# Reordering the sample-attention and index-score stages on the tensor engine: values products and mixing moved behind the next sequence's first matmuls

A Trainium2 kernel in raw Bass, reviewed for correctness before it was run.

## The reference

~~~python
import math
import jax, jax.numpy as jnp
from jax import lax
import numpy as np
D_MODEL = 2048
BATCH = 1
SEQ = 512
DEPTH = 2
DEC_BATCH = 8
DEC_SEQ = 4
PAST_LEN = 2048
PAGE_SIZE = 128
N_HEADS = 8
HEAD_DIM = 128
N_KV_HEADS = 2
ATT_W = N_HEADS * HEAD_DIM
KV_W = N_KV_HEADS * HEAD_DIM
N_IDX_HEADS = 16
IDX_DIM = 64
TOPK_MAX = 256
CONV_W = D_MODEL // 2
CONV_K = 31
ROPE_THETA = 500000.0
QBLOCK = 128
EPS = 1e-6
IN_WIDTHS = (ATT_W, KV_W, KV_W, N_IDX_HEADS * IDX_DIM, IDX_DIM, N_IDX_HEADS, ATT_W, 2 * CONV_W, CONV_W, 2 * D_MODEL)
N_IN = sum(IN_WIDTHS)
kernel_name = 'dsa_conformer_gated_hybrid_step'
F32 = jnp.float32
def rms_norm(x, g):
    xf = x.astype(F32)
    y = xf * lax.rsqrt(jnp.mean(xf * xf, axis=-1, keepdims=True) + EPS)
    return (y * g.astype(F32)).astype(x.dtype)
def layer_norm(x, g, b):
    xf = x.astype(F32)
    mu = jnp.mean(xf, axis=-1, keepdims=True)
    xc = xf - mu
    y = xc * lax.rsqrt(jnp.mean(xc * xc, axis=-1, keepdims=True) + EPS)
    return (y * g.astype(F32) + b.astype(F32)).astype(x.dtype)
def rope(x, pos):
    rd = x.shape[-1] // 4
    half = rd // 2
    inv = ROPE_THETA ** (-jnp.arange(half, dtype=F32) / half)
    ang = pos.astype(F32)[:, None] * inv[None, :]
    cos = jnp.cos(ang)[:, None, :]
    sin = jnp.sin(ang)[:, None, :]
    xf = x.astype(F32)
    x1 = xf[..., :half]
    x2 = xf[..., half:rd]
    out = jnp.concatenate([x1 * cos - x2 * sin, x2 * cos + x1 * sin, xf[..., rd:]], axis=-1)
    return out.astype(x.dtype)
def split_in(z):
    offs = []
    acc = 0
    for w in IN_WIDTHS[:-1]:
        acc += w
        offs.append(acc)
    return jnp.split(z, offs, axis=-1)
def dsa_attend(q, qi, wi, k, v, ki, q_pos, top_k):
    b, t = q.shape[:2]
    n_keys = k.shape[1]
    dots = jnp.einsum('bthd,bsd->bths', qi.astype(F32), ki.astype(F32)) * (IDX_DIM ** -0.5)
    score = jnp.einsum('bths,bth->bts', jax.nn.relu(dots), wi.astype(F32))
    visible = jnp.arange(n_keys, dtype=jnp.int32)[None, :] <= q_pos[:, None]
    score = jnp.where(visible[None], score, -jnp.inf)
    _, idx = lax.top_k(score, top_k)
    valid = idx <= q_pos[None, :, None]
    take = jax.vmap(lambda rows, ids: rows[ids])
    kg = take(k, idx).astype(F32)
    vg = take(v, idx).astype(F32)
    qg = q.astype(F32).reshape(b, t, N_KV_HEADS, N_HEADS // N_KV_HEADS, HEAD_DIM)
    s = jnp.einsum('btkgd,btnkd->btkgn', qg, kg) * (HEAD_DIM ** -0.5)
    s = jnp.where(valid[:, :, None, None, :], s, -jnp.inf)
    p = jax.nn.softmax(s, axis=-1)
    o = jnp.einsum('btkgn,btnkd->btkgd', p, vg)
    return o.reshape(b, t, ATT_W).astype(q.dtype)
def attend_blocked(q, qi, wi, k, v, ki, top_k):
    b, s = q.shape[:2]
    nb = s // QBLOCK
    def to_blocks(a):
        return jnp.moveaxis(a.reshape((b, nb, QBLOCK) + a.shape[2:]), 1, 0)
    starts = jnp.arange(nb, dtype=jnp.int32) * QBLOCK
    def one(args):
        qb, qib, wib, s0 = args
        pos = s0 + jnp.arange(QBLOCK, dtype=jnp.int32)
        return dsa_attend(qb, qib, wib, k, v, ki, pos, top_k)
    o = lax.map(one, (to_blocks(q), to_blocks(qi), to_blocks(wi), starts))
    return jnp.moveaxis(o, 0, 1).reshape(b, s, ATT_W)
def mixer_layer(x, c, q_pos, top_k, k_past, v_past, ki_past, conv_past,
                norm_g, w_ada, b_ada, w_in, q_norm_g, k_norm_g, idx_k_norm_g,
                conv_w, conv_b, conv_ln_g, conv_ln_b, w_attn_out, w_conv_out, w_out):
    b, t, _ = x.shape
    mod = jax.nn.silu(c) @ w_ada + b_ada
    shift, scale, gate = jnp.split(mod, 3, axis=-1)
    h = rms_norm(x, norm_g) * (1 + scale[:, None]) + shift[:, None]
    zq, zk, zv, zqi, zki, zwi, zga, zglu, zgc, zmerge = split_in(h @ w_in)
    q = rope(rms_norm(zq.reshape(b, t, N_HEADS, HEAD_DIM), q_norm_g), q_pos)
    k = rope(rms_norm(zk.reshape(b, t, N_KV_HEADS, HEAD_DIM), k_norm_g), q_pos)
    v = zv.reshape(b, t, N_KV_HEADS, HEAD_DIM)
    qi = rope(zqi.reshape(b, t, N_IDX_HEADS, IDX_DIM), q_pos)
    ki = rope(rms_norm(zki, idx_k_norm_g)[:, :, None], q_pos)[:, :, 0]
    wi = zwi * (N_IDX_HEADS ** -0.5)
    if k_past is None:
        attn = attend_blocked(q, qi, wi, k, v, ki, top_k)
    else:
        k_all = jnp.concatenate([k_past.astype(k.dtype), k], axis=1)
        v_all = jnp.concatenate([v_past.astype(v.dtype), v], axis=1)
        ki_all = jnp.concatenate([ki_past.astype(ki.dtype), ki], axis=1)
        attn = dsa_attend(q, qi, wi, k_all, v_all, ki_all, q_pos, top_k)
    y_att = (attn * jax.nn.silu(zga)) @ w_attn_out
    za, zb = jnp.split(zglu, 2, axis=-1)
    u = za * jax.nn.sigmoid(zb)
    if conv_past is None:
        conv_past = jnp.zeros((b, CONV_K - 1, CONV_W), u.dtype)
    conv_in = jnp.concatenate([conv_past.astype(u.dtype), u], axis=1)
    new_conv = conv_in[:, -(CONV_K - 1):]
    d = lax.conv_general_dilated(conv_in, conv_w[:, None, :].astype(u.dtype), window_strides=(1,),
                                 padding='VALID', dimension_numbers=('NWC', 'WIO', 'NWC'),
                                 feature_group_count=CONV_W) + conv_b
    d = layer_norm(d, conv_ln_g, conv_ln_b)
    y_conv = (jax.nn.silu(d) * jax.nn.silu(zgc)) @ w_conv_out
    g_att, g_conv = jnp.split(jax.nn.sigmoid(zmerge), 2, axis=-1)
    out = (g_att * y_att + g_conv * y_conv) @ w_out
    x = x + gate[:, None] * out
    return x, k, v, ki, new_conv
def setup_inputs(seed: int = 0) -> dict:
    key = jax.random.key(seed)
    ks = jax.random.split(key, 24)
    n_pages = PAST_LEN // PAGE_SIZE
    n_phys = (DEC_BATCH * n_pages * 5) // 4
    nrm = jax.random.normal
    page_table = jax.random.permutation(ks[8], n_phys)[:DEC_BATCH * n_pages].reshape(DEC_BATCH, n_pages).astype(jnp.int32)
    return {
        'x_prompt': nrm(ks[0], (BATCH, SEQ, D_MODEL), F32),
        'x_sample': nrm(ks[1], (DEC_BATCH, DEC_SEQ, D_MODEL), F32),
        'c_prompt': nrm(ks[2], (BATCH, D_MODEL), F32),
        'c_sample': nrm(ks[3], (DEC_BATCH, D_MODEL), F32),
        'cache_k': nrm(ks[4], (DEPTH, n_phys, PAGE_SIZE, N_KV_HEADS, HEAD_DIM), F32),
        'cache_v': nrm(ks[5], (DEPTH, n_phys, PAGE_SIZE, N_KV_HEADS, HEAD_DIM), F32),
        'cache_kidx': nrm(ks[6], (DEPTH, n_phys, PAGE_SIZE, IDX_DIM), F32),
        'state_conv': 0.5 * nrm(ks[7], (DEPTH, DEC_BATCH, CONV_K - 1, CONV_W), F32),
        'page_table': page_table,
        'norm_g': 1.0 + 0.02 * nrm(ks[9], (DEPTH, D_MODEL), F32),
        'w_ada': 0.5 * D_MODEL ** -0.5 * nrm(ks[10], (DEPTH, D_MODEL, 3 * D_MODEL), F32),
        'b_ada': 0.01 * nrm(ks[11], (DEPTH, 3 * D_MODEL), F32),
        'w_in': D_MODEL ** -0.5 * nrm(ks[12], (DEPTH, D_MODEL, N_IN), F32),
        'q_norm_g': 1.0 + 0.02 * nrm(ks[13], (DEPTH, HEAD_DIM), F32),
        'k_norm_g': 1.0 + 0.02 * nrm(ks[14], (DEPTH, HEAD_DIM), F32),
        'idx_k_norm_g': 1.0 + 0.02 * nrm(ks[15], (DEPTH, IDX_DIM), F32),
        'conv_w': CONV_K ** -0.5 * nrm(ks[16], (DEPTH, CONV_K, CONV_W), F32),
        'conv_b': 0.01 * nrm(ks[17], (DEPTH, CONV_W), F32),
        'conv_ln_g': 1.0 + 0.02 * nrm(ks[18], (DEPTH, CONV_W), F32),
        'conv_ln_b': 0.01 * nrm(ks[19], (DEPTH, CONV_W), F32),
        'w_attn_out': ATT_W ** -0.5 * nrm(ks[20], (DEPTH, ATT_W, D_MODEL), F32),
        'w_conv_out': CONV_W ** -0.5 * nrm(ks[21], (DEPTH, CONV_W, D_MODEL), F32),
        'w_out': D_MODEL ** -0.5 * nrm(ks[22], (DEPTH, D_MODEL, D_MODEL), F32),
    }
def reference(x_prompt, x_sample, c_prompt, c_sample, cache_k, cache_v, cache_kidx, state_conv, page_table,
              norm_g, w_ada, b_ada, w_in, q_norm_g, k_norm_g, idx_k_norm_g,
              conv_w, conv_b, conv_ln_g, conv_ln_b, w_attn_out, w_conv_out, w_out):
    seq = x_prompt.shape[1]
    dec_batch, dec_seq = x_sample.shape[:2]
    n_pages = page_table.shape[1]
    page = cache_k.shape[2]
    past_len = n_pages * page
    pos_p = jnp.arange(seq, dtype=jnp.int32)
    pos_s = past_len + jnp.arange(dec_seq, dtype=jnp.int32)
    topk_p = min(TOPK_MAX, seq // 4)
    topk_s = min(TOPK_MAX, (past_len + dec_seq) // 4)
    xp, xs = x_prompt, x_sample
    kps, vps, kips, cps, kss, vss, kiss, css = [], [], [], [], [], [], [], []
    for l in range(DEPTH):
        lp = (norm_g[l], w_ada[l], b_ada[l], w_in[l], q_norm_g[l], k_norm_g[l], idx_k_norm_g[l],
              conv_w[l], conv_b[l], conv_ln_g[l], conv_ln_b[l], w_attn_out[l], w_conv_out[l], w_out[l])
        xp, kp, vp, kip, cp = mixer_layer(xp, c_prompt, pos_p, topk_p, None, None, None, None, *lp)
        k_past = cache_k[l][page_table].reshape(dec_batch, past_len, N_KV_HEADS, HEAD_DIM)
        v_past = cache_v[l][page_table].reshape(dec_batch, past_len, N_KV_HEADS, HEAD_DIM)
        ki_past = cache_kidx[l][page_table].reshape(dec_batch, past_len, IDX_DIM)
        xs, ks_, vs_, kis_, cs_ = mixer_layer(xs, c_sample, pos_s, topk_s, k_past, v_past, ki_past, state_conv[l], *lp)
        kps.append(kp); vps.append(vp); kips.append(kip); cps.append(cp)
        kss.append(ks_); vss.append(vs_); kiss.append(kis_); css.append(cs_)
    return (xp, xs, jnp.stack(kps), jnp.stack(vps), jnp.stack(kips), jnp.stack(cps),
            jnp.stack(kss), jnp.stack(vss), jnp.stack(kiss), jnp.stack(css))
_drawn_inputs = setup_inputs
def setup_inputs(seed=0):
    import zlib
    import numpy as np
    out = dict(_drawn_inputs(seed))
    spreads = {}
    factors = {'cache_k': 4.664,
     'cache_v': 3.641,
     'cache_kidx': 3.973,
     'norm_g': 2.694,
     'b_ada': 3.951,
     'q_norm_g': 8.0,
     'k_norm_g': 2.905,
     'idx_k_norm_g': 2.765,
     'conv_b': 8.0,
     'conv_ln_g': 8.0,
     'conv_ln_b': 8.0}
    for name, (base, spread) in spreads.items():
        noise = np.random.default_rng([zlib.crc32(name.encode()), seed]).standard_normal(out[name].shape)
        drawn = base * np.exp(spread * noise) if base else spread * noise
        out[name] = __import__('jax').numpy.asarray(drawn.astype(out[name].dtype))
    for name, factor in factors.items():
        out[name] = (out[name] * factor).astype(out[name].dtype)
    return out
~~~

## The kernel before

This version passed the check below.

Parts that the change does not touch are left out, as marked.

~~~python
from contextlib import ExitStack
import concourse.bass as bass
from concourse import mybir
F32 = mybir.dt.float32
F32R = mybir.dt.float32r
I32 = mybir.dt.int32
ACT = mybir.ActivationFunctionType
ALU = mybir.AluOpType
AX_X = mybir.AxisListType.X
ds = bass.ds
P = 128
DEPTH, DM, SEQ, SEQS, STEPS = 2, 2048, 512, 8, 4
NS = SEQS * STEPS
TOK = SEQ + NS
HALF = TOK // 2
KT = DM // P
PAST, PAGE = 2048, 128
PAGES = PAST // PAGE
NKEY = PAST + STEPS
HEADS, HD, KVH, IH, ID = 8, 128, 2, 16, 64
GROUP = HEADS // KVH
ATT, KVW, CW_, TAPS = HEADS * HD, KVH * HD, DM // 2, 31
HIST = TAPS - 1
TOPK_P = min(256, SEQ // 4)
TOPK_S = min(256, NKEY // 4)
EPS = 1e-6
NEG = -3.0e38
BIG = 1.0e30
QT = SEQ // P
BLK = 32
CT_ = CW_ // P
C_Q = 0
C_K = C_Q + ATT
C_V = C_K + KVW
C_QI = C_V + KVW
C_KI = C_QI + IH * ID
C_WI = C_KI + ID
C_GA = C_WI + IH
C_GLU = C_GA + ATT
C_GC = C_GLU + 2 * CW_
C_MG = C_GC + CW_
N_KI, N_QI, N_K, N_V, N_Q, N_GLU, N_MA, N_GC, N_MB, N_GA, N_MG, N_OUT, NG = 0, 1, 5, 6, 7, 11, 19, 27, 31, 39, 43, 51, 59
SETS = 67
CHUNKS = DEPTH * NG * 4
R_NORM, R_BADA, R_QG, R_KG, R_IG, R_CB, R_LG, R_LB, N_PAR = 0, 16, 64, 65, 66, 67, 75, 83, 91
T_ID, T_ONE, T_ONE64, T_SWQ, T_SWI, T_TRI, T_TRIB, T_EXP = (P * i for i in range(8))
T_UMS = T_EXP + P
T_COMB = T_UMS + STEPS
T_ROWS = T_COMB + 9
N_CON = 1072
T_CQ, T_SQ, T_CI, T_SI = (N_CON + i * TOK for i in range(4))
T_MASK = N_CON + 4 * TOK
N_TAB = T_MASK + 2 * SEQS * NS
H_TOK = 5
H_DOTS = 8
H_QI = 41
H_KX = 68
H_KTAIL = H_KX + 32
H_SUM = 109
H_TOPP = 113
H_LP = 142
H_AS = 200
A_STEP = 6
H_COMB = H_AS + A_STEP * 7 + 10
def tables():
# ... lines 66 to 71 left out
    pos = np.concatenate([np.arange(SEQ), np.tile(PAST + np.arange(STEPS), SEQS)]).astype(np.float32)
# ... lines 73 to 118 left out
W_LANDED = []
# ... lines 120 to 125 left out
ADA_FIRST = 64
ADA_ALL = 192
ADA_IN_MG = 28
def ada_slot(d):
    if d < ADA_FIRST:
        return (d + 6) % 7
    x = d - ADA_FIRST
    return 4 + x % 3 if x < ADA_IN_MG else 4 + (x - ADA_IN_MG) % 8
def ada_sem(d):
    return ada_slot(d) % 8
def ada_landed_at(d):
    return 16 * sum(1 for x in range(d + 1) if ada_sem(x) == ada_sem(d))
def ada_before(d):
    return max([x + 1 for x in range(d) if ada_slot(x) == ada_slot(d)], default=0)
def ada_by(p):
    return ADA_ALL if p > 60 else ADA_FIRST + (p if p <= ADA_IN_MG else ADA_IN_MG + 23 * (p - ADA_IN_MG) // 8)
ADA_TAIL = range(ADA_ALL - 8, ADA_ALL)
def ada_range(n, i, half):
    p = 4 * (n - N_MG - 1) + i
    return range(ada_by(p), ada_by(p + 1)) if p >= 0 and half == 1 else range(0)
def ada_turns(n, i, half):
    p = 4 * (n - N_MG - 1) + i
    return [d // 4 for d in range(ada_by(p - 1), ada_by(p)) if d % 4 == 3] if p >= 1 and half == 1 else []
def ada_loads(n, i):
    p = 4 * (n - N_MG - 1) + i
    def begun(d):
        use = next(x for x in range(61) if d < ada_by(x + 1))
        return max(use - 2, 0, ADA_IN_MG if ada_slot(d) >= 7 else 0)
    return [d for d in range(ADA_FIRST, ADA_ALL) if begun(d) == p]
PACKS = [(u, 2, 2 * P) for u in range(8, 16, 2)] + [(u, 1, P * (u // 8 + 1)) for u in range(16, 32)]
PACK_OF = {u + x: y for y, (u, n, _) in enumerate(PACKS) for x in range(n)}
U0, UNITS = 8, 24
assert TOPK_P >= P
def ada_columns(e):
    l, g = divmod(e, 24)
    return (l, g // 2 + 8 * (g % 2)) if e < 16 else (l, g)
FIRST_TILES = {11: range(0, 3), 12: range(3, 6), 13: range(6, 8), 14: range(8, 10), 15: range(10, 12)}
LAST_TILES = range(12, 16)
def hs_made(l, k):
    return k // 4 + 1 if l == 0 else 2 * l + (3 if k == 0 else 4)
def h_made(l, k):
    return 20 * l + 5 * (k // 4) + k % 4 + 2
def taps_by(h):
    if h < H_DOTS:
        return 0
    if h < 40:
        return h - 7
    if h < 64:
        return 32 + 2 * (h - 39)
    return min(CT_ * TAPS, 82 + (27 * (h - 64) + 6) // 7)
def halves_p(h):
    return max(0, min(3 * 16, 16 * (h - H_TOPP + 1) // 9))
def halves_s(h):
    if h < H_LP + 28:
        return max(0, (4 * (h - H_LP + 2) + 2) // 3)
    return min(64, 40 + (5 * (h - H_LP - 27) + 3) // 4)
H_BIAS = next(h for h in range(256) if halves_s(h) == 64)
P_UNITS = [(qt, g, hp) for qt in range(QT) for g in range(KVH) for hp in range(2)]
def p_start(w):
    return H_LP + (w if w < 8 else 8 + 2 * (w - 8))
def p_part(l, w, part):
    return l * 24 + (w if w < 8 else 8 + 2 * (w - 8) + part)
def turn_at(b, j):
    return H_AS + A_STEP * b + (0, 1, 3, 4)[j]
def logits_at(b):
    return H_AS + A_STEP * b + 5
def ptail_at(b):
    return logits_at(b) + 1
def pturn_at(b):
    return logits_at(b) + 2
def values_at(b):
    return logits_at(b) + 3
def swaps(g):
    if g == N_V:
        return []
    if g < N_K:
        return [(a + 8 * s, a + 8 - 8 * s, 8) for a in (0, ID) for s in range(2)]
    return [(16 * s, 16 - 16 * s, 16) for s in range(2)]
def swap_landed(l, g, m):
    tiles = [x for x in range(N_GLU) if not (x == N_KI and m == 1)]
    return 16 * sum(len(swaps(x)) * (l + (x <= g)) for x in tiles)
def staged_at(n, i):
    x = 8 * (n - 1) + 2 * i
    return [divmod(y, PAGES) for y in (x, x + 1) if 0 <= x < SEQS * PAGES]
TT = [(0, P), (P, P), (2 * P, P), (3 * P, P), (SEQ, NS)]
QOFF = [0, P, 3 * P, 6 * P]
NPR = 10 * P
def trunk_kernel(nc, x_prompt, x_sample, c_prompt, c_sample, cache_k, cache_v, cache_kidx, state_conv, page_table,
                 norm_g, w_ada, b_ada, w_in, q_norm_g, k_norm_g, idx_k_norm_g, conv_w, conv_b, conv_ln_g, conv_ln_b,
                 w_attn_out, w_conv_out, w_out, table,
                 y_prompt, y_sample, k_prompt, v_prompt, ki_prompt, cv_prompt, k_sample, v_sample, ki_sample, cv_sample):
    n_phys = cache_k.shape[1]
    with ExitStack() as ctx:
        x_spill = nc.dram_tensor("x_spill", [P, KT, TOK], F32).ap()
        gate_spill = nc.dram_tensor("gate_spill", [P, 2 * KT, TOK], F32).ap()
        yc_spill = nc.dram_tensor("yc_spill", [P, CT_, TOK], F32).ap()
        kx_near = nc.dram_tensor("kx_near", [DEPTH, SEQS, PAGES, PAGE, ID], F32).ap()
        k_near = nc.dram_tensor("k_near", [DEPTH, SEQS, PAGES, PAGE, KVW], F32).ap()
        v_near = nc.dram_tensor("v_near", [DEPTH, SEQS, PAGES, PAGE, KVW], F32).ap()
        bias_spill = nc.dram_tensor("bias_spill", [NS, NKEY], F32).ap()
        def at(word, name, shape, dt=F32):
            assert word % 8 == 0
            with ExitStack() as area:
                if word:
                    area.enter_context(nc.sbuf_tensor(f"gap_{name}", [P, word], F32))
                return area.enter_context(nc.sbuf_tensor(name, shape, dt))
        act_hi = at(0, "act_hi", [P, KT, TOK], F32R)
        x_v = at(0, "x_v", [P, KT, TOK])
        act_lo = at(8704, "act_lo", [P, KT, TOK], F32R)
        raw = at(17408, "raw", [P, 4, 4, 256])
        w_hi_t = at(21504, "w_hi_t", [P, 2, 4, 256], F32R)
        w_lo_t = at(23552, "w_lo_t", [P, 2, 4, 256], F32R)
        con = at(25600, "con", [P, N_CON])
        mod = at(26672, "mod", [P, DEPTH, 48, 9])
        par = at(27536, "par", [P, DEPTH, N_PAR])
        cw = at(27720, "cw", [P, DEPTH, CT_, TAPS])
        c_pad = at(28216, "c_pad", [P, KT, 32])
        pages = at(28728, "pages", [1, SEQS * PAGES], I32)
        top8 = at(28856, "top8", [P, 8])
        peak_p = at(28864, "peak_p", [P, 2, 2])
        npeak_p = at(28872, "npeak_p", [P, 2, 2])
        sum_p = at(28880, "sum_p", [P, 2, 2])
        rsum_p = at(28888, "rsum_p", [P, 2, 2])
        eps = at(28896, "eps", [P, 1])
        C = 28904
        q_att = at(C, "q_att", [P, HEADS, TOK])
        k_new = at(C + 4352, "k_new", [P, KVH, TOK])
        v_tok = at(C + 5440, "v_tok", [P, 5, KVW])
        stage = at(C + 6720, "stage", [P, 8, TOK])
        gate = at(C + 6720, "gate", [P, 4, TOK])
        qi = at(C + 11072, "qi", [P, 8, TOK])
        ki_new = at(C + 15424, "ki_new", [P, TOK])
        wi_new = at(C + 15968, "wi_new", [IH, TOK])
        cs = at(C + 16512, "cs", [P, 4, TOK])
        mask_t = at(C + 18688, "mask_t", [P, 2, SEQS, NS])
        k_tok = at(C + 8896, "k_tok", [P, 5, KVW])
        ki_tok = at(C + 10176, "ki_tok", [P, 5, ID])
        wi_tok = at(C + 10496, "wi_tok", [P, QT, IH])
        mixw = at(C + 10560, "mixw", [P, 2, SEQS, NS])
        conv = at(C + 16512, "conv", [P, CT_ + 1, TOK])
# ... lines 266 to 330 left out
        acc = ctx.enter_context(nc.psum_tensor("acc", [P, 4, 512], F32))
        aux = ctx.enter_context(nc.psum_tensor("aux", [P, 4, 512], F32))
# ... lines 333 to 345 left out
        names = """w_landed0 w_landed1 w_landed2 w_landed3 w_hi w_lo w_used m0_done acc0_free acc1_free
# ... lines 347 to 356 left out
            k_landed0 k_landed1 k_landed2 k_turned k_cp_a k_cp_b logits_s brep_in0 brep_in1 sraw_done exp_s ps_ready pts_ps pts_done
            v_landed0 v_landed1 v_landed2 v_landed3 pv_s o_done peaks_ps peaks_done part_exp part_done part_ps w_done attn_ps ao_s
            ag_done split_hi split_lo gcv_in gat_in merged m_hi_done m_lo_done x_old_in0 x_old_in1 x_new_done
            kx_staged kv_staged y_turned y_stored0 y_stored1 dve""".split()
        sems = {n: ctx.enter_context(nc.semaphore(n)) for n in names}
        S = type("Sems", (), sems)
# ... lines 363 to 389 left out
        def _(sp):
# ... lines 391 to 519 left out
            def window(l, h):
# ... lines 521 to 539 left out
                for b in range(2, SEQS):
                    at_ = logits_at(b - 2) + 3
                    if h == at_ - at_ % 2:
                        load_bias(l, b)
# ... lines 544 to 547 left out
                for b in range(SEQS):
                    for j in range(4):
                        at_ = H_AS - 4 + j // 2 if b == 0 else values_at(b - 1) + 1 + j // 2
                        if h == at_ - at_ % 2:
                            load_v(l, b, j)
                at_ = logits_at(SEQS - 1) + 3
                if h == at_ - at_ % 2:
                    sp.wait_ge(S.yc_stored, 64 * (l + 1))
# ... lines 556 to 688 left out
        def _(act):
# ... lines 690 to 780 left out
            def window(l, h):
# ... lines 782 to 848 left out
                for b in range(SEQS):
                    for j in range(4):
                        if h == turn_at(b, j):
# ... lines 852 to 857 left out
                            act.activation(k_t[:, j, 0, :], aux[:, 0, :], ACT.Copy).then_inc(S.k_cp_a, 1)
                    if h == logits_at(b):
                        act.wait_ge(S.sraw_done, 8 * l + b + 1)
                        act.activation(probs_s[:, :], probs_s[:, :], ACT.Exp, bias=npeak_s[:, b:b + 1],
# ... lines 862 to 951 left out
        def _(pe):
# ... lines 953 to 1073 left out
            def dots_s(l, b):
# ... lines 1075 to 1081 left out
                last.then_inc(S.sdots_ready, 1)
            def mix_s(l, b):
                pe.wait_ge(S.srelu_done, 9 * l + b + 1)
                if b == 0:
# ... lines 1086 to 1089 left out
                        c, j = (f + p) % 2, 2 * f + p
                        last = pe.matmul(aux[32 * j:32 * j + 32, 3, :], mixw[64 * c:64 * c + 64, c, b, :], relu_s[64 * c:64 * c + 64, p, :],
                                         start=b == 0, stop=b == SEQS - 1)
                last.then_inc(S.mixed, 1)
            def dots_tail(l):
                pe.wait_ge(S.srelu_done, 9 * l + 8)
                pe.wait_ge(S.conv_s_done, 8 * l + 8)
                for b in range(SEQS):
                    last = pe.matmul(aux[0:64, 2, STEPS * b:STEPS * b + STEPS], qi_blk[0:64, b, :],
                                     ki_new[0:64, SEQ + STEPS * b:SEQ + STEPS * b + STEPS], start=True, stop=True)
                last.then_inc(S.sdots_ready, 1)
            def mix_tail(l):
                pe.wait_ge(S.srelu_done, 9 * l + 9)
                for b in range(SEQS):
                    last = pe.matmul(aux[0:NS, 2, 256:256 + STEPS], mixw[0:64, 0, b, :], relu_tail[:, STEPS * b:STEPS * b + STEPS],
                                     start=b == 0, stop=b == SEQS - 1)
                last.then_inc(S.mixed, 1)
            def logits_p(l, w):
                qt, g, hp = P_UNITS[w]
                n = P * (qt + 1)
                if w == 0:
                    pe.wait_ge(S.cstd_done, l + 1)
                else:
                    pe.wait_ge(S.praw_done, 16 * l + w)
                for x in range(2):
                    last = pe.matmul(aux[:, x, 0:n], q_att[:, GROUP * g + 2 * hp + x, qt * P:qt * P + P], k_new[:, g, 0:n], start=True, stop=True)
                last.then_inc(S.logits_p, 1)
            def turn_p(l, w, part):
                qt = P_UNITS[w][0]
                pe.wait_ge(S.p_ready, 16 * l + w + 1)
                if w == 0:
                    pe.wait_ge(S.sc_ready, l + 1)
                need(pe, S.ptc_p, p_part(l, w, part))
                for kk in range(2 * part, min(2 * part + 2, qt + 1)):
                    for x in range(2):
                        c0 = 256 * (kk - 2 * part) + P * x
                        last = pe.transpose(aux[:, 2, c0:c0 + P], probs_p[:, w % 2, x, kk * P:kk * P + P], ident)
                last.then_inc(S.ptr_p, 1)
            def values_p(l, w, part):
                qt, g, _ = P_UNITS[w]
                pe.wait_ge(S.ptc_p, p_part(l, w, part) + 1)
                if part == 0:
                    need(pe, S.ao_p, 16 * l + w)
                for kk in range(2 * part, min(2 * part + 2, qt + 1)):
                    c0 = 256 * (kk - 2 * part)
                    last = pe.matmul(aux[:, 3, 0:256], v_tok[:, kk, g * HD:(g + 1) * HD], pt_p[:, part, c0:c0 + 256],
                                     start=kk == 0, stop=kk == qt)
                last.then_inc(S.pv_p, 1)
            def turn_k(l, b, j):
                q = 32 * l + 4 * b + j
                pe.wait_ge(k_landed[q % 3], 16 * (q // 3 + 1))
                need(pe, S.k_cp_a, q)
                need(pe, S.k_cp_b, q)
                if b == 0 and j == 0:
                    pe.wait_ge(S.praw_done, 16 * l + 16)
                for g in range(KVH):
                    for kk in range(4):
                        last = pe.transpose(aux[:, g, P * kk:P * kk + P], k_ring[:, q % 3, kk, g * HD:(g + 1) * HD], ident)
                last.then_inc(S.k_turned, 1)
            def logits_s(l, b):
                pe.wait_ge(S.k_cp_a, 32 * l + 4 * b + 4)
                pe.wait_ge(S.k_cp_b, 32 * l + 4 * b + 4)
                pe.wait_ge(S.q_blocked, 2 * l + 2)
                if b == 0:
                    pe.wait_ge(S.ptc_p, 24 * (l + 1))
                    pe.wait_ge(S.ao_p, 16 * (l + 1))
                else:
                    pe.wait_ge(S.pts_done, 8 * l + b)
                    pe.wait_ge(S.o_done, 8 * l + b)
                for g in range(KVH):
                    for j in range(4):
                        pe.matmul(aux[32 * j:32 * j + 32, 2, :], q_blk[:, b, g, :], k_t[:, j, g, :], start=g == 0, stop=g == 1)
                for g in range(KVH):
                    for j in range(4):
                        last = pe.matmul(aux[32 * j:32 * j + 32, 3, 0:STEPS], q_blk[:, b, g, :],
                                         k_new[:, g, SEQ + STEPS * b:SEQ + STEPS * b + STEPS], start=g == 0, stop=g == 1)
                last.then_inc(S.logits_s, 1)
            def turn_s(l, b):
                pe.wait_ge(S.ps_ready, 8 * l + b + 1)
                for kk in range(4):
                    pe.transpose(aux[:, 2, P * kk:P * kk + P], probs_s[:, P * kk:P * kk + P], ident)
                pe.transpose(aux[0:NS, 3, 8:8 + P], p_tail[:, :], ident).then_inc(S.pts_ps, 1)
            def values_s(l, b):
                pe.wait_ge(S.pts_done, 8 * l + b + 1)
                need(pe, S.o_done, 8 * l + b)
                for j in range(4):
                    pe.wait_ge(v_landed[j], 16 * (8 * l + b + 1))
                for kk in range(4):
                    for j in range(4):
                        pe.matmul(aux[32 * j:32 * j + 32, 3, 136:136 + KVW], pt_s[:, P * kk + 32 * j:P * kk + 32 * j + 32], v_page[j][:, kk, :],
                                  start=kk == 0, stop=kk == 3 and j < 3)
                pe.matmul(aux[96:128, 3, 136:136 + KVW], pt_tail[:, 96:128], v_tok[0:NS, 4, :], start=False, stop=True).then_inc(S.pv_s, 1)
            def window(l, h):
                if h == H_TOK:
                    turn_tok(l)
                for y, (u, _, _) in enumerate(PACKS):
                    if h == H_DOTS + u:
                        dots_p(l, y)
                for c in range(CT_):
                    if h == 8 * c + 6:
                        turn_state(l, c)
                    if h == 8 * c + 12:
                        turn_u(l, c)
                b, s = divmod(h - H_KX, 4)
                if 0 <= b < SEQS:
                    if s == 0:
                        turn_kx(l, b)
                    if s == 1:
                        dots_s(l, b)
                    if s == 3:
                        mix_s(l, b)
                if h == H_KTAIL:
                    dots_tail(l)
                if h == H_KTAIL + 1:
                    mix_tail(l)
                if h == H_SUM + 4:
                    pe.wait_ge(S.mean_in, l + 1)
                    fp32_pair(0, ones, ln_sum[:, :]).then_inc(S.mean_ps, 1)
                if h == H_SUM + 16:
                    pe.wait_ge(S.cvar_in, 8 * l + 8)
                    fp32_pair(0, ones, ln_sum[:, :]).then_inc(S.var_ps, 1)
                for w in range(16):
                    for part in range(2 if w >= 8 else 1):
                        if h == p_start(w) + 3 + part:
                            values_p(l, w, part)
                for w in range(16):
                    if h == p_start(w):
                        logits_p(l, w)
                    for part in range(2 if w >= 8 else 1):
                        if h == p_start(w) + 2 + part:
                            turn_p(l, w, part)
                for b in range(SEQS):
                    if h == values_at(b):
                        values_s(l, b)
                    if h == pturn_at(b):
                        turn_s(l, b)
                    for j in range(4):
                        if h == turn_at(b, j):
                            turn_k(l, b, j)
                    if h == logits_at(b):
                        logits_s(l, b)
                if h == H_COMB:
                    pe.wait_ge(S.exp_s, 8 * l + 8)
                    pe.transpose(aux[0:SEQS, 2, 0:P], peak_s[:, :], ident)
                    pe.transpose(aux[0:SEQS, 2, P:2 * P], sum_s[:, :], ident).then_inc(S.peaks_ps, 1)
                if h == H_COMB + 2:
                    pe.wait_ge(S.part_done, l + 1)
                    pe.transpose(aux[:, 2, 256:256 + SEQS], part_z[:, :], ident[0:SEQS, 0:SEQS]).then_inc(S.part_ps, 1)
                if h == H_COMB + 3:
                    pe.wait_ge(S.w_done, l + 1)
                    pe.wait_ge(S.o_done, 8 * l + 8)
                    for b in range(SEQS):
                        for g in range(KVH):
                            last = pe.matmul(aux[:, 3, NS * b + 16 * g:NS * b + 16 * g + 16], o_part[b][:, g * HD:(g + 1) * HD],
                                             w_rows[:, b, 16 * g:16 * g + 16], start=True, stop=True)
                    last.then_inc(S.attn_ps, 1)
            def aside(l, n, i, half):
                if 1 <= n <= N_GLU and i < 2 and half == 0:
                    tile_extras(l, n - 1, i)
                if N_GLU <= n < N_MG:
                    window(l, 8 * (n - N_GLU) + 2 * i + half)
                if l == 0 and n == 0 and i == 0 and half == 0:
                    turn_rows(ADA_FIRST // 4 - 1)
                if l == 0 and n > N_MG:
                    for d in ada_range(n, i, half):
                        ada(d)
                    for e in ada_turns(n, i, half):
                        turn_rows(e)
                if l == 1 and n == 0 and i == 3:
                    turn_rows(ADA_ALL // 4 - 2 + half)
            pe.wait_ge(S.tables_in, 80)
            for k in range(KT):
                last = pe.transpose(aux[:, 1, 9 * k:9 * k + 9], c_rows[:, k * P:(k + 1) * P], ident[0:9, 0:9])
            last.then_inc(S.c_turned, 1)
            pe.wait_ge(S.c_ready, 1)
            for e in range(ADA_FIRST // 4):
                for i in range(4):
                    ada(4 * e + i)
                if e == 1:
                    pe.wait_ge(S.params_in, 192 * DEPTH)
                    for l in range(DEPTH):
                        pe.transpose(aux[:, 2, N_PAR * l:N_PAR * l + N_PAR], par_rows[:, l, :], ident[0:N_PAR, 0:N_PAR])
                        for j in range(CT_):
                            c0 = TAPS * (CT_ * l + j)
                            last = pe.transpose(aux[:, 3, c0:c0 + TAPS], conv_rows[:, l, j * P:(j + 1) * P], ident[0:TAPS, 0:TAPS])
                    last.then_inc(S.params_turned, 1)
                    pe.wait_ge(S.params_ready, 1)
                    pe.wait_ge(S.rows_in, 48)
                if e >= 1:
                    turn_rows(e - 1)
                if 1 <= e <= KT // 2:
                    for k in (2 * e - 2, 2 * e - 1):
                        need(pe, S.x_copied, 2 * (k - 1))
                        for t, (t0, n) in enumerate(TT):
                            out = acc[:, 2 * (k % 2), t0:t0 + n] if t < 4 else acc[:, 2 * (k % 2) + 1, 0:n]
                            last = pe.transpose(out, x_rows[0:n, t, k * P:(k + 1) * P], ident[0:n, 0:n])
                        last.then_inc(S.x_turned, 1)
                if e == 10:
                    sum_squares(0)
            for l in range(DEPTH):
                if l >= 1:
                    sum_squares(l)
                    turn_rows(ADA_ALL // 4 - 3)
                    for d in ADA_TAIL:
                        ada(d)
                for n in range(NG):
                    for i in range(4):
                        for m in range(2):
                            half_chunk(l, n, i, m)
                            aside(l, n, i, m)
        @block.vector
        def _(dve):
# ... lines 1302 to 1582 left out
            def keep_o(l, b):
                dve.wait_ge(S.pv_s, 8 * l + b + 1)
                dve.tensor_copy(o_part[b][:, :], aux[:, 3, 136:136 + KVW]).then_inc(S.o_done, 1)
            def peaks(l):
                dve.wait_ge(S.peaks_ps, l + 1)
# ... lines 1588 to 1612 left out
            def keep_s(l):
                dve.wait_ge(S.attn_ps, l + 1)
                for b in range(SEQS):
                    ins = dve.tensor_copy(q_att[:, :, SEQ + STEPS * b:SEQ + STEPS * b + STEPS],
                                          aux[:, 3, NS * b:NS * b + NS].rearrange("p (h t) -> p h t", t=STEPS))
                ins.then_inc(S.ao_s, 1)
            def normalise(l, s):
                if s == -1:
                    st.wait()
                    dve.wait_ge(S.conv_s_done, 8 * l + 8)
                    st.then(dve.tensor_tensor(conv[:, 0:CT_, SEQ:TOK], d_s[:, :, :], bc(par[:, l, R_CB:R_CB + CT_], NS), ALU.add))
                    st.wait()
                    dve.wait_ge(S.sc_moved, 64 * (l + 1))
                    for a in range(2):
                        dve.wait_ge(u_stored[a], 128 * (l + 1))
                    st.then(dve.tensor_tensor(ln_sum[:, :], conv[:, 0, :], conv[:, 1, :], ALU.add))
                    for c in range(2, CT_):
                        st.wait()
                        ins = dve.tensor_tensor(ln_sum[:, :], ln_sum[:, :], conv[:, c, :], ALU.add)
                        st.then(ins) if c < CT_ - 1 else ins.then_inc(S.mean_in, 1)
                if 8 <= s < 16:
                    c = s - 8
                    dve.wait_ge(S.csq_done, 8 * l + c + 1)
                    if c == 0:
                        dve.wait_ge(S.mean_ps, l + 1)
                        dve.tensor_copy(ln_sum[:, :], ln_sq[:, 0, :]).then_inc(S.cvar_in, 1)
                    else:
                        dve.wait_ge(S.cvar_in, 8 * l + c)
                        dve.tensor_tensor(ln_sum[:, :], ln_sum[:, :], ln_sq[:, c % 2, :], ALU.add).then_inc(S.cvar_in, 1)
                if s == 17:
                    dve.wait_ge(S.cstd_done, l + 1)
                    dve.reciprocal(ln_rstd[:, :], ln_rstd[:, :]).then_inc(S.rstd_ready, 1)
            def window(l, h):
                for c in range(CT_):
                    if h == 8 * c + 7:
                        make_u(l, c)
                    if h == 8 * c + 8:
                        conv_samples(l, c)
                    if h == 8 * c + 6:
                        take_state(l, c)
                if h == H_TOK:
                    tok(l)
                if U0 <= h - H_DOTS < U0 + UNITS:
                    score(l, h - H_DOTS)
                if h == H_QI:
                    turn_qi(l)
                if h == H_KTAIL + 2:
                    dve.wait_ge(S.mixed, 9 * l + 9)
                    st.then(dve.tensor_copy(sc4[:, :], aux[:, 3, :]))
                    dve.tensor_tensor(sc_s[:, PAST:NKEY], aux[0:NS, 2, 256:256 + STEPS], con[0:NS, T_UMS:T_UMS + STEPS], ALU.min).then_inc(S.sc_ready, 1)
                normalise(l, h - H_SUM)
                for w in range(16):
                    if h == p_start(w) + 1:
                        norm_p(l, w)
                    if h == p_start(w):
                        softmax_p(l, w)
                    if h == p_start(w) + (4 if w >= 8 else 3):
                        keep_p(l, w)
                if h == H_AS - 2:
                    turn_q(l)
                for b in range(SEQS):
                    if h == ptail_at(b):
                        tail_s(l, b)
                    if h == logits_at(b):
                        softmax_s(l, b)
                    for j in range(4):
                        if h == turn_at(b, j):
                            keep_k(l, b, j)
                    if h == values_at(b):
                        keep_o(l, b)
                if h == H_COMB:
                    peaks(l)
                if h == H_COMB + 1:
                    parts(l)
                if h == H_COMB + 2:
                    weights(l)
                if h == H_COMB + 3:
                    keep_s(l)
                taps = range(taps_by(h - 1), taps_by(h))
                if taps and h % 2 == 1:
                    dve.wait_ge(S.w_lo, w_chunk(l, N_GLU, 0) + h // 2 + 2)
                for t in taps:
                    tap(l, t)
                for x in range(halves_p(h - 1), halves_p(h)):
                    top_p(l, x)
                for x in range(halves_s(h - 1), halves_s(h)):
                    top_s(l, x)
            def gated_conv(l, n, m):
                t = 2 * (n - N_GC) + m
                dve.wait_ge(acc_free[m], acc_set(l, n) + 1)
                dve.wait_ge(S.silu_done, 8 * l + t + 1)
                dve.tensor_tensor(conv[:, t, :], conv[:, t, :], gate[:, t % 4, :], ALU.mult).then_inc(S.gc_done, 1)
            def gated_attn(l, n, m):
                t = 2 * (n - N_GA) + m
                dve.wait_ge(acc_free[m], acc_set(l, n) + 1)
                if t == 0:
                    dve.wait_ge(S.ao_p, 16 * l + 16)
                dve.tensor_tensor(q_att[:, t, 0:SEQ], q_att[:, t, 0:SEQ], gate[:, t % 4, 0:SEQ], ALU.mult)
                dve.tensor_copy(ga_s[:, t, :], gate[:, t % 4, SEQ:TOK]).then_inc(S.ga_used, 1)
            def rest_of(l, k):
                dve.wait_ge(S.split_hi, 17 * l + k + 1)
                src, n = (yc[:, k, :], TOK) if k < 8 else (q_att[:, k - 8, 0:SEQ], SEQ)
                dve.tensor_tensor(act_lo[:, k, 0:n], src, act_hi[:, k, 0:n].bitcast(F32), ALU.subtract).then_inc(S.split_lo, 1)
            def rest_of_samples(l):
                dve.wait_ge(S.split_hi, 17 * l + 17)
                dve.tensor_tensor(act_lo[:, 8:16, SEQ:TOK], q_att[:, :, SEQ:TOK], act_hi[:, 8:16, SEQ:TOK].bitcast(F32),
                                  ALU.subtract).then_inc(S.split_lo, 1)
            def merge_conv(l, c, m):
                n = N_MG + c
                if c >= 1:
                    dve.wait_ge(S.m_lo_done, 16 * l + 2 * c - 1 + m)
                if m == 0:
                    dve.wait_ge(S.gcv_in, 16 * (8 * l + c + 1))
                    dve.wait_ge(S.m0_done, acc_set(l, n, 0) + 1)
                else:
                    dve.wait_ge(S.w_used, w_chunk(l, n, 1) + 1)
                dve.tensor_tensor(pair(tmp[:, m, :]), accv(m), pair(gates[:, m, :]), ALU.mult).then_inc(acc_free[m], 1)
            def merge_attn(l, c, m):
                n, k = N_MG + c, 2 * c + m
                if m == 0:
                    dve.wait_ge(S.gat_in, 16 * (8 * l + c + 1))
                    dve.wait_ge(S.m0_done, acc_set(l, n, 1) + 1)
                else:
                    dve.wait_ge(S.w_used, w_chunk(l, n, 3) + 1)
                dve.tensor_tensor(pair(gates[:, 2 + m, :]), accv(m), pair(gates[:, 2 + m, :]), ALU.mult).then_inc(acc_free[m], 1)
                dve.wait_ge(acc_free[m], acc_set(l, n, 1) + 1)
                dve.tensor_tensor(tmp[:, m, :], tmp[:, m, :], gates[:, 2 + m, :], ALU.add).then_inc(S.merged, 1)
            def rest_of_merged(l, c, m):
                k = 2 * c + m
                dve.wait_ge(S.m_hi_done, 16 * l + k + 1)
                dve.tensor_tensor(m_lo[:, k, :], tmp[:, m, :], m_hi[:, k, :].bitcast(F32), ALU.subtract).then_inc(S.m_lo_done, 1)
            def new_x(l, c, m):
                n, k = N_OUT + c, 2 * c + m
                old, g = x_old[:, 2 * (c % 2) + m, :], mod[:, l, 32 + k, :]
                if m == 0:
                    dve.wait_ge(x_old_in[c % 2], 16 * (4 * l + c // 2 + 1))
                    dve.wait_ge(S.m0_done, acc_set(l, n) + 1)
# ... lines 1750 to 1841 left out
_INS = ['x_prompt', 'x_sample', 'c_prompt', 'c_sample', 'cache_k', 'cache_v', 'cache_kidx', 'state_conv', 'page_table',
        'norm_g', 'w_ada', 'b_ada', 'w_in', 'q_norm_g', 'k_norm_g', 'idx_k_norm_g', 'conv_w', 'conv_b', 'conv_ln_g',
        'conv_ln_b', 'w_attn_out', 'w_conv_out', 'w_out']
_OUTS = [(1, SEQ, DM), (SEQS, STEPS, DM), (DEPTH, 1, SEQ, KVH, HD), (DEPTH, 1, SEQ, KVH, HD), (DEPTH, 1, SEQ, ID),
         (DEPTH, 1, HIST, CW_), (DEPTH, SEQS, STEPS, KVH, HD), (DEPTH, SEQS, STEPS, KVH, HD), (DEPTH, SEQS, STEPS, ID),
         (DEPTH, SEQS, HIST, CW_)]
def kernel(**inputs):
# ... lines 1849 to 1854 left out
    for name in _INS:
        a = _np.ascontiguousarray(inputs[name])
        arrays[f"in_{name}_dram"] = a
        args.append(nc.dram_tensor(f"in_{name}_dram", a.shape, _mybir.dt.from_np(a.dtype), kind="ExternalInput").ap())
    t = tables()
    arrays["in_table_dram"] = t
    args.append(nc.dram_tensor("in_table_dram", t.shape, _mybir.dt.from_np(t.dtype), kind="ExternalInput").ap())
    for i, shape in enumerate(_OUTS):
        args.append(nc.dram_tensor(f"out_{i}_dram", shape, _mybir.dt.float32, kind="ExternalOutput").ap())
# ... lines 1864 to 1867 left out
~~~

## The change

The change software-pipelines the per-sequence sample work so that the tensor engine does not idle between dependent stages. The probability-times-values product of sequence b now runs right after the logits of sequence b+1, and the index-score mix of sequence b-1 runs after the dots of sequence b. The wait on `o_done` leaves `logits_s`, because that copy now follows the next logits. The vector engine's `keep_o` moves behind `softmax_s` to match the new order.

~~~diff
--- before.py
+++ after.py
@@ -193,9 +193,9 @@
     return logits_at(b) + 1
 def pturn_at(b):
     return logits_at(b) + 2
 def values_at(b):
-    return logits_at(b) + 3
+    return logits_at(b + 1) if b < SEQS - 1 else logits_at(b) + 3
 def swaps(g):
     if g == N_V:
         return []
     if g < N_K:
@@ -1154,9 +1154,8 @@
                     pe.wait_ge(S.ptc_p, 24 * (l + 1))
                     pe.wait_ge(S.ao_p, 16 * (l + 1))
                 else:
                     pe.wait_ge(S.pts_done, 8 * l + b)
-                    pe.wait_ge(S.o_done, 8 * l + b)
                 for g in range(KVH):
                     for j in range(4):
                         pe.matmul(aux[32 * j:32 * j + 32, 2, :], q_blk[:, b, g, :], k_t[:, j, g, :], start=g == 0, stop=g == 1)
                 for g in range(KVH):
@@ -1195,9 +1194,11 @@
                     if s == 0:
                         turn_kx(l, b)
                     if s == 1:
                         dots_s(l, b)
-                    if s == 3:
+                        if b >= 1:
+                            mix_s(l, b - 1)
+                    if s == 3 and b == SEQS - 1:
                         mix_s(l, b)
                 if h == H_KTAIL:
                     dots_tail(l)
                 if h == H_KTAIL + 1:
@@ -1218,17 +1219,18 @@
                     for part in range(2 if w >= 8 else 1):
                         if h == p_start(w) + 2 + part:
                             turn_p(l, w, part)
                 for b in range(SEQS):
-                    if h == values_at(b):
-                        values_s(l, b)
                     if h == pturn_at(b):
                         turn_s(l, b)
                     for j in range(4):
                         if h == turn_at(b, j):
                             turn_k(l, b, j)
                     if h == logits_at(b):
                         logits_s(l, b)
+                for b in range(SEQS):
+                    if h == values_at(b):
+                        values_s(l, b)
                 if h == H_COMB:
                     pe.wait_ge(S.exp_s, 8 * l + 8)
                     pe.transpose(aux[0:SEQS, 2, 0:P], peak_s[:, :], ident)
                     pe.transpose(aux[0:SEQS, 2, P:2 * P], sum_s[:, :], ident).then_inc(S.peaks_ps, 1)
@@ -1677,8 +1679,9 @@
                         softmax_s(l, b)
                     for j in range(4):
                         if h == turn_at(b, j):
                             keep_k(l, b, j)
+                for b in range(SEQS):
                     if h == values_at(b):
                         keep_o(l, b)
                 if h == H_COMB:
                     peaks(l)
~~~

## The check

The check is the build for the chip, then a run in the instruction-level simulator with its race detector on. The run must end, and the outputs must be finite and agree with the reference within bounds. The ways it can end:

A. it passes
B. a data race: two accesses to the same memory (SBUF, PSUM or DRAM) that nothing orders, a PSUM bank conflict among them
C. a semaphore race: a wait that different increments can meet, or an increment or clear that is not ordered with a wait and can change what the wait sees
D. deadlock or hang: instructions wait on each other for ever, whether the build finds the cycle, the simulator stops, or the run times out
E. NaN or inf turns up in an output or on the way
F. wrong values: finite, but they differ from the reference by more than the check allows
G. a read of memory that was never written or still holds another tile's data, or an access out of bounds
H. the build refuses the kernel: no space, an operand or instruction that the hardware rules do not allow, or a check of the builder such as low-precision accumulation
I. the chip stops the program with an error

## The review, before the run

**Schedule.** `logits_at(b)` is 205+6b. `values_at(b)` moves from 208+6b to 211+6b for b<7 and stays at 250 for b=7. At h=211 the tensor engine issues `logits_s(1)`, then `values_s(0)`. At h=213 it issues `turn_s(1)`.

**Deadlock.** `logits_s(b)` waits on `pts_done` for b-1, which comes from `turn_s(b-1)` four steps earlier. Keeping the old `o_done` wait would have made a cycle, and it was removed. `values_s(b)` needs `o_done` at 8l+b, meaning `keep_o(b-1)`, which follows `values_s(b-1)`. `load_v(b)` moves to h=206+6b. If it waits for the preceding product, that product is at h=205+6b, so it is no tighter than before. No cycle found.

**Counts.** `pv_s`, `o_done`, `logits_s`, `pts_done` and `mixed` keep the same number of increments per layer (8, 8, 8, 8, 9). The mix still covers b=0..7 in order: 0..6 at s==1 of the next sequence, 7 at s==3. Its `start=b == 0` and `stop=b == SEQS - 1` remain right.

**`pt_s`, `pt_tail`.** These are single buffers. `values_s(b)` precedes `turn_s(b+1)` in the tensor queue, so the copy that refills them cannot start early. Safe.

**`o_part`.** One tile per sequence. Safe.

**Accumulation groups in aux bank 3.** The tail-logit group (columns 0:4) is closed before `values_s` opens columns 136:392. A start clears bits, not data, so the values remain correct.

**Mix and dots.** Previously `mix_s(b)` waited on `srelu_done` before `dots_s(b+1)`. That order protected the dots banks and `relu_s`. Now `dots_s(b)` and its increment of `sdots_ready` come first, so explicit waits are needed in `dots_s`, `turn_kx` and the relu. Those bodies are not shown. `dots_tail` waits on `srelu_done` even though `mix_s(7)` already did, and `mixed` is incremented for every b. Both suggest that explicit waits exist. Moderate doubt.

**aux bank 3, the place that deserves the least trust.** `logits_s(b+1)` writes `aux[32 * j:32 * j + 32, 3, 0:STEPS]` on all four quadrants and signals `S.logits_s`. `softmax_s(b+1)`, on the vector engine at the same h, must then fetch those four columns from bank 3.

The next tensor instructions are `values_s(b)`, writing `aux[32 * j:32 * j + 32, 3, 136:136 + KVW]`: same bank, same four quadrants. Its waits are `pts_done` at 8l+b+1, `o_done` at 8l+b, and `v_landed`. The first was already met by `logits_s(b+1)`. The second concerns the copy two sequences behind the new logits. The third concerns only page loads. None covers the vector engine's read for b+1; no wait on `sraw_done` was added.

For l=0, b=0, `values_s(0)` can start as soon as the last matmul of `logits_s(1)` issues. It is 17 fp32 matmuls of 256 columns, so it spans the time in which softmax drains banks 2 and 3. The columns are disjoint, so the numbers need not change. The Trainium skill's "PSUM — Partial Sum Buffer" page states that two engines touching the same bank and quadrant collide even at disjoint columns.

The old code kept to this discipline. `logits_s` waited for `o_done` although columns 0:4 and 136:392 do not overlap. `turn_s` waits for `ps_ready`, after the softmax reads. `values_s` was issued only after that.

**`keep_o(b-1)` against `turn_s(b)`.** `keep_o(b-1)` precedes `tail_s(b)` in the vector queue. If `tail_s` raises `ps_ready`, as the names imply, `turn_s(b)` is ordered behind it, and so is `logits_s(b+1)`.

**Numerics, shapes, space.** No operand, shape or allocation changes.

Chances: A 0.17, B 0.72, C 0.02, D 0.04, E 0.01, F 0.02, G 0.01, H 0.005, I 0.005.

Forecast: B

## The result

The version failed with a data race.

~~~text
PsumBankConflict: PSUM bank conflict (core 0): DVE READ(aux) and the earlier PE WRITE(aux) both use PSUM bank 7, partitions 0-31, and nothing orders them: the earlier instruction is PE instruction #8152 and engine DVE is only synchronized with PE instructions through #8139. Two engines may not access one 2048-byte PSUM bank within the same 32-partition quadrant at the same time, reads included and whether or not their bytes overlap (here partitions 0-31 on PE and 0-127 on DVE): the bank is one single-ported RAM per partition and the hardware does not arbitrate. On trn2 the NEFF runs to completion and NRT reports TRAINIUM_NC_ERROR_TYPE_PSUM_COLLISION (NRT_EXEC_COMPLETED_WITH_ERR, code 1004), a colliding read can return corrupted data and a colliding Activation or DVE write is mostly dropped; measured for every pairing of a PE write, an Activation read or write and a DVE read or write in one block, clean across quadrants and across banks. Order the two with a semaphore wait, or put them on different banks. (neuron-cc's scheduler fences such pairs, in a pass concourse does not run; Tile serializes the accesses to each PSUM bank.)
Prior Instruction I-22461 :  PE Matmult out=[dt.float32@aux_set+1672:[[2048, 32], [1, 256]]] in=[dt.float32@v_page0_set+768:[[1024, 128], [1, 256]], dt.float32@pt_s_set+384:[[512, 128], [1, 32]]] start_tensor_calc=False stop_tensor_calc=True tile_size=(128, 32) tile_position=(0, 0) 
Current Instruction I-43249 : DVE TENSOR_TENSOR_REDUCE_ADD_MAX wait:S[pts_ps]>=1 out=[dt.float32@probs_s_set:[[516, 128], [1, 516]], dt.float32@peak_s_set+1:[[8, 128], [1, 1]]] in=[dt.float32@aux_set+1024:[[2048, 128], [1, 516]], dt.float32@bias_s1_set:[[516, 128], [1, 516]], -300000000000000000000000000000000000000, 0.08838834764831845] isa_opcode=174 verify=True op_name=TENSOR_TENSOR_REDUCE_ADD_MAX rd1_en=True subdim=0 shape=CustomDveShape.TTSS imm2=0.0 row=1 perf_max=0 stateful=False 
~~~

## The repair

A later version passed the same check. Against the failing version:

~~~diff
--- before.py
+++ after.py
@@ -188,19 +188,19 @@
 def turn_at(b, j):
     return H_AS + A_STEP * b + (0, 1, 3, 4)[j]
 def logits_at(b):
     return H_AS + A_STEP * b + 5
 def ptail_at(b):
     return logits_at(b) + 1
 def pturn_at(b):
     return logits_at(b) + 2
 def values_at(b):
-    return logits_at(b + 1) if b < SEQS - 1 else logits_at(b) + 3
+    return logits_at(b) + 3
 def swaps(g):
     if g == N_V:
         return []
     if g < N_K:
         return [(a + 8 * s, a + 8 - 8 * s, 8) for a in (0, ID) for s in range(2)]
     return [(16 * s, 16 - 16 * s, 16) for s in range(2)]
 def swap_landed(l, g, m):
     tiles = [x for x in range(N_GLU) if not (x == N_KI and m == 1)]
     return 16 * sum(len(swaps(x)) * (l + (x <= g)) for x in tiles)
@@ -1149,18 +1149,19 @@
             def logits_s(l, b):
                 pe.wait_ge(S.k_cp_a, 32 * l + 4 * b + 4)
                 pe.wait_ge(S.k_cp_b, 32 * l + 4 * b + 4)
                 pe.wait_ge(S.q_blocked, 2 * l + 2)
                 if b == 0:
                     pe.wait_ge(S.ptc_p, 24 * (l + 1))
                     pe.wait_ge(S.ao_p, 16 * (l + 1))
                 else:
                     pe.wait_ge(S.pts_done, 8 * l + b)
+                    pe.wait_ge(S.o_done, 8 * l + b)
                 for g in range(KVH):
                     for j in range(4):
                         pe.matmul(aux[32 * j:32 * j + 32, 2, :], q_blk[:, b, g, :], k_t[:, j, g, :], start=g == 0, stop=g == 1)
                 for g in range(KVH):
                     for j in range(4):
                         last = pe.matmul(aux[32 * j:32 * j + 32, 3, 0:STEPS], q_blk[:, b, g, :],
                                          k_new[:, g, SEQ + STEPS * b:SEQ + STEPS * b + STEPS], start=g == 0, stop=g == 1)
                 last.then_inc(S.logits_s, 1)
             def turn_s(l, b):
@@ -1214,28 +1215,27 @@
                         if h == p_start(w) + 3 + part:
                             values_p(l, w, part)
                 for w in range(16):
                     if h == p_start(w):
                         logits_p(l, w)
                     for part in range(2 if w >= 8 else 1):
                         if h == p_start(w) + 2 + part:
                             turn_p(l, w, part)
                 for b in range(SEQS):
+                    if h == values_at(b):
+                        values_s(l, b)
                     if h == pturn_at(b):
                         turn_s(l, b)
                     for j in range(4):
                         if h == turn_at(b, j):
                             turn_k(l, b, j)
                     if h == logits_at(b):
                         logits_s(l, b)
-                for b in range(SEQS):
-                    if h == values_at(b):
-                        values_s(l, b)
                 if h == H_COMB:
                     pe.wait_ge(S.exp_s, 8 * l + 8)
                     pe.transpose(aux[0:SEQS, 2, 0:P], peak_s[:, :], ident)
                     pe.transpose(aux[0:SEQS, 2, P:2 * P], sum_s[:, :], ident).then_inc(S.peaks_ps, 1)
                 if h == H_COMB + 2:
                     pe.wait_ge(S.part_done, l + 1)
                     pe.transpose(aux[:, 2, 256:256 + SEQS], part_z[:, :], ident[0:SEQS, 0:SEQS]).then_inc(S.part_ps, 1)
                 if h == H_COMB + 3:
                     pe.wait_ge(S.w_done, l + 1)
@@ -1674,19 +1674,18 @@
                     turn_q(l)
                 for b in range(SEQS):
                     if h == ptail_at(b):
                         tail_s(l, b)
                     if h == logits_at(b):
                         softmax_s(l, b)
                     for j in range(4):
                         if h == turn_at(b, j):
                             keep_k(l, b, j)
-                for b in range(SEQS):
                     if h == values_at(b):
                         keep_o(l, b)
                 if h == H_COMB:
                     peaks(l)
                 if h == H_COMB + 1:
                     parts(l)
                 if h == H_COMB + 2:
                     weights(l)
                 if h == H_COMB + 3:
~~~

## Which parts matter

Each of these was run through the same check:

- only the part of the repair at lines 197 to 197 (from `return logits_at(b + 1) if b < SEQS - 1 else logits_at(b) + 3`) of the failing version: passed the check
- only the part of the repair at lines 1158 to 1158 (from `for g in range(KVH):`) of the failing version: deadlocked ("DeadlockException: Deadlock detected! / simulate(): machine quiescent with 54 timeline(s) still parked — deadlock: /   core 0 I-11424: parked on DeviceAcquire { device: Engine { engine: Activation, component: WAIT_STAGE }, role: OTHER, parts: DeviceParts { mask: 65535, mode: 0 } }")
- only the part of the repair at lines 1230 to 1232 (from `for b in range(SEQS):`) of the failing version: deadlocked ("DeadlockException: Deadlock detected! / simulate(): machine quiescent with 29 timeline(s) still parked — deadlock: /   core 0 I-11432: parked on SemWait { wait: SyncWait { sync_type: semaphore, id: 220, ant_name: Some("pts_ps"), wait_mode: sem_ge_imm, wait_value: Some(2), wait_reg: None }, receive_overhead_ns: 4 }")
- only the part of the repair at lines 1683 to 1683 (from `for b in range(SEQS):`) of the failing version: passed the check

## Why

**The fault.** Three edits in the change make it together. `values_at(b)` becomes `logits_at(b + 1)`, and on the PE `values_s` moves into a second loop behind the one that holds `logits_s`, so at h=211 the PE issues `logits_s(1)` and then `values_s(0)`. On the vector engine a new `for b in range(SEQS):` puts `keep_o(0)` behind `softmax_s(1)` at the same h.

The order of events for l=0:

1. `logits_s(1)` writes aux banks 2 and 3 and increments `logits_s`.
2. The PE goes straight on to `values_s(0)`. Its waits are `pts_done`, `o_done` at 8l+b = 0, and `v_landed`. None concerns the next softmax.
3. `softmax_s(1)` reads bank 3 on the DVE with nothing ordering it against step 2.

**The message fits by count.**

- The DVE input starts at `aux_set+1024`, which is column 0 of aux bank 2, and runs 516 columns. The last four lie in aux bank 3, PSUM bank 7. The output `peak_s_set+1` is column 1, so this is b=1.
- The PE write goes to `aux_set+1672` = 3·512 + 136 on partitions 0-31. `v_page0_set+768` and `pt_s_set+384` give kk=3, j=0, the 13th matmul of `values_s`.
- At h=211 no other sample step falls between `logits_s(1)` and `values_s(0)`. If #8139 is the last matmul of `logits_s(1)`, the 13th after it is #8152. The DVE is synchronized through #8139, so it knew of the logits but not of the values product.

**What repairs it.** Two parts pass alone, and both are real cures.

- Line 197, `return logits_at(b) + 3`. `values_s(b)` then follows `turn_s(b)`, which waits on `ps_ready`, and `keep_o(b)` is back at an earlier h than `softmax_s(b+1)`. That undoes the delay of the values product.
- Line 1683, removing the extra DVE `for b in range(SEQS):`. In the single loop b=0 comes before b=1, so at h=211 `keep_o(0)` runs before `softmax_s(1)`. `keep_o` waits on `pv_s` at 8l+b+1, so the DVE passes the end of `values_s(0)` before the softmax reads bank 3. This keeps the new PE order.

**What does not.**

- Line 1158, the restored `pe.wait_ge(S.o_done, 8 * l + b)`, deadlocks alone. In PE code order `logits_s(1)`, the waiter, stands before `values_s(0)`. It waits for `keep_o(0)`, which waits for `pv_s` from `values_s(0)`, still behind it in the same queue. The message names only an Activation instruction, so this cycle is read from the code.
- Restoring line 197 without that wait passes. A likely reason is that `logits_s(b)` still waits on `k_cp_b`. If `keep_k` raises it on the DVE, its increments for j=2 and 3 follow `keep_o(b-1)` in that queue. The body of `keep_k` is not shown.
- Lines 1230 to 1232 deadlock alone. The label covers only the deleted lines. With `values_s` never issued, `keep_o(0)` waits for ever on `pv_s`, `tail_s(1)` is not reached, and `turn_s(1)` presumably never gets `ps_ready`. That fits the wait on `pts_ps` for 2. Whether the companion insertion was part of that run is not stated.
- With line 197 restored, `values_at(b)` = 208+6b shares its h with no other sample step on either engine, so the PE and DVE loop order stops mattering.
- The move of `mix_s` is untouched by the repair and has nothing to do with the failure.

**Not settled.** The body of `softmax_s` is left out, so its wait on `logits_s` is inferred from the #8139 figure. Ordering the PE behind the softmax with a wait on `sraw_done` was not run.

## On a chip

It would do harm whenever the two overlap. The skill page "PSUM — Partial Sum Buffer" says a TensorE write and a VectorE read in one bank and quadrant collide even at disjoint columns, that the run then ends with status 1004, and that the read mostly returns wrong data. Whether these two overlap in a given run depends on timing, which nothing shown measures.

## The review in hindsight

The forecast and the place were right. The deciding step was listing the waits of `values_s(b)` and finding that "None covers the vector engine's read for b+1", then treating bank 3 as one resource although columns 0:4 and 136:392 are disjoint. The message names the pair foretold, `values_s(0)` against `softmax_s(1)`.

There is one real flaw. The review looked for the missing order only among the PE's waits ("no wait on `sraw_done` was added"). It did not test the DVE side, where `keep_o(b)` waits on `pv_s` and would have ordered the read if it had stayed ahead of `softmax_s(b+1)`. The split DVE loop in the diff is a necessary part of the fault, and removing that one line passed the check. The PE order alone is therefore not the race.

Its reading that the old `logits_s` waited for `o_done` was right. The line-197 run passed without that wait, so with `values_at(b)` at 208+6b passing the check did not depend on it.

## What to carry to other kernels

When a stage is delayed past the next trip's first stage, list for each PSUM bank every access by every engine in the new order, and ask of each pair on different engines which wait orders it, counting the whole bank and quadrant rather than columns. Check both engines' queues: on its own engine, a wait carried by a consumer such as `keep_o` orders what comes after it in that queue and not what comes before, so moving it behind another read can remove an order that no line states. Before putting back a removed wait, check that nothing it depends on, directly or through another engine, is behind it in the same queue.
